# A change to a kernel

A Trainium2 kernel in Tile for eight cores. Each change is traced through the code before it is run; then its result is given, and at the end why.

## The inputs

From the reference program:

~~~python
D_MODEL = 1024
BATCH = 1
SEQ = 1024
DEPTH = 1
CHUNK = 64
Q_BLOCK = 128
N_HEADS_ATTN = 8
HEAD_DIM = 64
V_HEAD_DIM = 2 * HEAD_DIM
QK_WIDTH = N_HEADS_ATTN * 2 * HEAD_DIM
ATTN_WIDTH = N_HEADS_ATTN * V_HEAD_DIM
POOL_WINDOWS = (2, 4, 8, 16)
N_POOL_GROUPS = len(POOL_WINDOWS)
POOL_WIDTH = D_MODEL
POOL_GROUP_WIDTH = POOL_WIDTH // N_POOL_GROUPS
N_BRANCHES = 2
IN_WIDTH = 2 * QK_WIDTH + ATTN_WIDTH + POOL_WIDTH + N_BRANCHES * D_MODEL
D_FF = 4 * D_MODEL
NUM_BUCKETS = 32
MAX_DISTANCE = 128
NORM_EPS = 1e-6
SUBLN_EPS = 1e-5
NEG_INF = -1e30
kernel_name = "chunk_causal_diffattn_pool_gated_hybrid"
_drawn_inputs = setup_float32
def setup_float32(seed: int = 0) -> dict:
    key = jax.random.key(0)
    ks = jax.random.split(key, 20)
    f32 = jnp.float32
    nrm = lambda k, shape, s: jax.random.normal(k, shape, f32) * s
    return {
        "x": nrm(ks[0], (BATCH, SEQ, D_MODEL), 1.0),
        "ln_mix_g": 1.0 + nrm(ks[1], (DEPTH, D_MODEL), 0.02),
        "w_in": nrm(ks[2], (DEPTH, D_MODEL, IN_WIDTH), D_MODEL ** -0.5),
        "rel_bias_table": nrm(ks[3], (NUM_BUCKETS, N_HEADS_ATTN), 0.5),
        "lambda_q1": nrm(ks[4], (DEPTH, HEAD_DIM), 0.1),
        "lambda_k1": nrm(ks[5], (DEPTH, HEAD_DIM), 0.1),
        "lambda_q2": nrm(ks[6], (DEPTH, HEAD_DIM), 0.1),
        "lambda_k2": nrm(ks[7], (DEPTH, HEAD_DIM), 0.1),
        "subln_g": 1.0 + nrm(ks[8], (DEPTH, V_HEAD_DIM), 0.02),
        "w_proj_attn": nrm(ks[9], (DEPTH, ATTN_WIDTH, D_MODEL), ATTN_WIDTH ** -0.5),
        "w_pool_grp": nrm(ks[10], (DEPTH, N_POOL_GROUPS, POOL_GROUP_WIDTH, POOL_GROUP_WIDTH), POOL_GROUP_WIDTH ** -0.5),
        "pool_scale": 1.0 + nrm(ks[11], (DEPTH, POOL_WIDTH), 0.02),
        "w_proj_pool": nrm(ks[12], (DEPTH, POOL_WIDTH, D_MODEL), POOL_WIDTH ** -0.5),
        "w_out": nrm(ks[13], (DEPTH, D_MODEL, D_MODEL), D_MODEL ** -0.5),
        "ln_mlp_g": 1.0 + nrm(ks[14], (DEPTH, D_MODEL), 0.02),
        "w_mlp_up": nrm(ks[15], (DEPTH, D_MODEL, D_FF), D_MODEL ** -0.5),
        "w_mlp_down": nrm(ks[16], (DEPTH, D_FF, D_MODEL), D_FF ** -0.5),
        "ln_final_g": 1.0 + nrm(ks[17], (D_MODEL,), 0.02),
    }
def setup_float32(seed=0):
    import zlib
    import numpy as np
    out = dict(_drawn_inputs(seed))
    spreads = {}
    factors = {'ln_mix_g': 2.938,
     'lambda_k1': 4.504,
     'lambda_q2': 4.8,
     'subln_g': 53.491,
     'pool_scale': 17.472,
     'ln_mlp_g': 10.74,
     'ln_final_g': 8.198}
    for name, (base, spread) in spreads.items():
        noise = np.random.default_rng([zlib.crc32(name.encode()), seed]).standard_normal(out[name].shape)
        drawn = base * np.exp(spread * noise) if base else spread * noise
        out[name] = __import__('jax').numpy.asarray(drawn.astype(out[name].dtype))
    for name, factor in factors.items():
        out[name] = (out[name] * factor).astype(out[name].dtype)
    return out
def setup_inputs():
    return {k: jnp.asarray(v).astype(jnp.bfloat16) for k, v in setup_float32(0).items()}
~~~

## The kernel

This version passes the check below.

~~~python
import math
import numpy as np
import ml_dtypes
from concourse import mybir, bass
from concourse.libnrt import PhysicalAddress, get_dma_mask_from_physical, logical_to_physical_core_id
from concourse.kernels.custom_comms.operand import DstId, remote_transfer
BF = mybir.dt.bfloat16
F32 = mybir.dt.float32
ALU = mybir.AluOpType
ACTF = mybir.ActivationFunctionType
AX = mybir.AxisListType
GR = [list(range(8))]
P = 128
EPS = 1e-6
SUB_EPS = 1e-5
LAM_INIT = 0.8 - 0.6 * math.exp(-0.3 * 0)
def input_shard_spec():
    c = ("core_a", "core_b", "hbm")
    return {"rel_bias_table": (None, c)}
def _bucket(rel):
    nb, max_exact = 16, 8
    out = []
    for r in rel:
        n = abs(int(r))
        b = nb if r > 0 else 0
        if n < max_exact:
            out.append(b + n)
        else:
            v = np.log(np.float32(n) / np.float32(max_exact)) / np.float32(math.log(128 / max_exact)) * np.float32(nb - max_exact)
            out.append(b + min(max_exact + int(np.float32(v)), nb - 1))
    return out
def _onehot():
    rel = [n - 255 for n in range(384)]
    m = np.zeros((32, 384), np.float32)
    for n, b in enumerate(_bucket(rel)):
        m[b, n] += 1.0
        m[15, n] -= 1.0
    return m
def _band():
    t = np.zeros((8, 128, 4, 128), np.float32)
    tp, tt = np.meshgrid(np.arange(128), np.arange(128), indexing="ij")
    eye = np.eye(128, dtype=np.float32)
    for c in range(8):
        w = (2, 4, 8, 16)[c // 2]
        inside = (tt - tp >= 0) & (tt - tp < w)
        t[c, :, 0] = inside / w - eye
        t[c, :, 1] = (tt + 128 - tp < w) / w
        first = inside / np.minimum(tt + 1, w) - eye
        hi = first.astype(ml_dtypes.bfloat16).astype(np.float32)
        t[c, :, 2] = hi
        t[c, :, 3] = first - hi
    return t.reshape(8 * 128, 512).astype(ml_dtypes.bfloat16)
def _cores(arm):
    lg = arm.logical
    me = lg % 8
    node4 = arm.node_id_4 & 1
    phys = [logical_to_physical_core_id(lg - me + r, node4, trn_type="TRN2") for r in range(8)]
    return me, phys
def _a2a(tc, cc, sem, src, dst):
    for arm in tc.SwitchCoreId([mybir.EngineType.Pool], n=256):
        me, phys = _cores(arm)
        masks = [get_dma_mask_from_physical(phys[me], phys[r]) for r in range(8)]
        taken, tr = 0, []
        for r in sorted(range(8), key=lambda r: bin(masks[r]).count("1")):
            free = masks[r] & ~taken
            eng = [e for e in range(16) if free >> e & 1][:2]
            m = sum(1 << e for e in eng)
            taken |= m
            pa = PhysicalAddress.from_phys(phys[r])
            tr.append(remote_transfer(dst_ids=[DstId(rid=pa.rid, pnc=pa.pnc)], dma_engine_mask=m,
                                      remote_sem=cc.sems[sem].sem, src=src[:, r, :], dst=dst[:, me, :]))
        cc.remote_dma_fused(tr)
    cc.wait_inc(cc.sems[sem], 16, acquire=[dst[:]])
def _send0(tc, cc, sem, src, dst, waits=(), done=()):
    for arm in tc.SwitchCoreId([mybir.EngineType.Pool], n=256):
        me, phys = _cores(arm)
        m = get_dma_mask_from_physical(phys[me], phys[0])
        eng = [e for e in range(16) if m >> e & 1][:8]
        pa = PhysicalAddress.from_phys(phys[0])
        cc.remote_dma_fused([remote_transfer(dst_ids=[DstId(rid=pa.rid, pnc=pa.pnc)],
                                             dma_engine_mask=sum(1 << e for e in eng),
                                             remote_sem=cc.sems[sem].sem, src=src, dst=dst(me))],
                            local_sem=cc.sems[-1])
        if me == 0:
            for k, t in waits:
                cc.wait_inc(cc.sems[k], 64, acquire=[t[:]])
        if done:
            cc.wait_inc(cc.sems[-1], 8 * len(done), acquire_for_writing=list(done), block_collective=True)
def kernel(tc, ins, outs):
    nc = tc.nc
    out = outs[0]
    V, S, G, T, SP = nc.vector, nc.scalar, nc.gpsimd, nc.tensor, nc.sync
    ident_d = nc.inline_tensor(np.eye(128).astype(ml_dtypes.bfloat16), name="c_ident")
    flip_d = nc.inline_tensor(np.ascontiguousarray(np.eye(128)[::-1]).astype(ml_dtypes.bfloat16), name="c_flip")
    oh_d = nc.inline_tensor(_onehot().astype(ml_dtypes.bfloat16), name="c_onehot")
    band_d = nc.inline_tensor(_band(), name="c_band")
    x_d = ins["x"][0]
    win_d = ins["w_in"][0].rearrange("(k p) (s c) -> p k s c", p=P, s=6)
    with tc.sbuf_pool(name="keep", bufs=1) as kp, \
         tc.sbuf_pool(name="wts", bufs=13) as wp, \
         tc.sbuf_pool(name="work", bufs=2) as wk, \
         tc.sbuf_pool(name="small", bufs=4) as sp4, \
         tc.psum_pool(name="ps", bufs=2) as pp, \
         nc.allow_non_contiguous_dma(reason="small strided loads"), \
         nc.allow_low_precision(reason="bf16 operands"), \
         tc.manual_schedule():
        early = tc.sbuf_pool(name="early", bufs=1, side="right")
        ep = early.__enter__()
        xt = [ep.tile([P, 1024], BF, name=f"x{i}") for i in range(8)]
        win = [ep.tile([P, 8, P], BF, name=f"win{s}") for s in range(4)]
        wg = ep.tile([P, 8, 256], BF, name="wg")
        ident = kp.tile([P, P], BF, name="ident")
        flip = kp.tile([P, P], BF, name="flip")
        g1 = kp.tile([P, 8], BF, name="g1")
        tab = kp.tile([32, 1], BF, name="tab")
        oh = ep.tile([32, 384], BF, name="oh")
        for i in range(4):
            SP.dma_start(out=xt[i][:], in_=x_d[i * P:(i + 1) * P, :])
        G.dma_start(out=ident[:], in_=ident_d[:, :])
        G.dma_start(out=tab[:], in_=ins["rel_bias_table"][:, :])
        G.dma_start(out=oh[:], in_=oh_d[:, :])
        G.dma_start(out=g1[:], in_=ins["ln_mix_g"][0].rearrange("(k p) -> p k", p=P))
        G.dma_start(out=flip[:], in_=flip_d[:, :])
        pid = SP.partition_id()
        for s in range(3):
            SP.dma_start(out=win[s][:], in_=win_d[:, :, s, bass.ds(pid * P, P)])
        for i in range(4, 8):
            SP.dma_start(out=xt[i][:], in_=x_d[i * P:(i + 1) * P, :])
        warm = wk.tile([P, 1024], BF, name="at")
        V.memset(warm[:], 0.0)
        one = kp.tile([P, 1], F32, name="one")
        V.memset(one[:], 1.0)
        S.activation(out=one[:], in_=one[:], func=ACTF.Exp)
        def heat(n, cols=512):
            wps = pp.tile([P, 512], F32, name="mm")
            for _ in range(n):
                T.matmul(out=wps[:, :cols], lhsT=warm[:, 0:P], rhs=warm[:, :cols], start=True, stop=True)
        heat(12)
        bsb = kp.tile([1, 384], BF, name="bsb")
        hank = kp.tile([P, 256], BF, name="hank")
        bv = bsb[0:1, :]
        hsrc = bass.AP(tensor=bv.tensor, offset=bv.offset, ap=[[bv.ap[0][0], 1], [1, P], [1, 256]])
        def ld_hank():
            bps = pp.tile([P, 384], F32, name="mm")
            T.matmul(out=bps[0:1, :], lhsT=tab[:], rhs=oh[:], start=True, stop=True)
            S.copy(out=bsb[:], in_=bps[0:1, :])
            SP.dma_start(out=hank[:], in_=hsrc)
        mhalf = kp.tile([P, 1], F32, name="mhalf")
        V.memset(mhalf[:], -0.5)
        qz = ep.tile([P, 2, 1024], BF, name="qz")
        V.memset(qz[64:128, 0, :], 0.0)
        V.memset(qz[0:64, 1, :], 0.0)
        hT = ep.tile([P, 8, 1024], BF, name="hT")
        kT = ep.tile([P, 1024], BF, name="kT")
        vt = ep.tile([P, 8, P], BF, name="vt")
        ut = ep.tile([P, 8, P], BF, name="ut")
        ssq = kp.tile([P, 8, 2], F32, name="ssq")
        ms = kp.tile([P, 8], F32, name="ms")
        rs = kp.tile([P, 8], F32, name="rs")
        sqa = wk.tile([P, 1024], BF, name="p0")
        sqv = wk.tile([P, 1024], BF, name="p1")
        def stats(i):
            S.activation(out=sqa[:, 0:512], in_=xt[i][:, 0:512], func=ACTF.Square, scale=1.0 / 32, accum_out=ssq[:, i, 0:1])
            V.scalar_tensor_tensor(out=sqv[:, 0:512], in0=xt[i][:, 512:1024], scalar=1.0 / 1024, in1=xt[i][:, 512:1024], op0=ALU.mult, op1=ALU.mult, accum_out=ssq[:, i, 1:2])
        def rstd(i):
            V.scalar_tensor_tensor(out=ms[:, i:i + 1], in0=ssq[:, i, 0:1], scalar=EPS, in1=ssq[:, i, 1:2], op0=ALU.add, op1=ALU.add)
            G.tensor_tensor(out=rs[:, i:i + 1], in0=ms[:, i:i + 1], in1=mhalf[:], op=ALU.pow)
        def scale_x(i):
            V.tensor_scalar(out=xt[i][:], in0=xt[i][:], scalar1=rs[:, i:i + 1], scalar2=None, op0=ALU.mult)
        def trans(i, act):
            tp = pp.tile([P, 8, P], BF, name="tp")
            for k in range(8):
                T.transpose(out=tp[:, k, :], in_=xt[i][:, k * P:(k + 1) * P], identity=ident[:])
            if act:
                S.copy(out=hT[:, :, i * P:(i + 1) * P], in_=tp[:])
            else:
                V.tensor_copy(out=hT[:, :, i * P:(i + 1) * P], in_=tp[:])
        def fold(eng, w, c, k0=0, k1=8):
            eng.tensor_tensor(out=w[:, k0:k1, :], in0=w[:, k0:k1, :], in1=g1[:, k0:k1].unsqueeze(2).to_broadcast([P, k1 - k0, c]), op=ALU.mult)
        def pj(w, n):
            ps = pp.tile([P, 512], F32, name="mm")
            for k in range(8):
                T.matmul(out=ps[:], lhsT=w[:, k, :], rhs=hT[:, k, n * 512:(n + 1) * 512], start=(k == 0), stop=(k == 7))
            return ps
        def pj_q(n):
            sl = slice(n * 512, (n + 1) * 512)
            ps = pj(win[0], n)
            S.mul(out=qz[0:64, 0, sl], in_=ps[0:64, :], mul=0.125)
            S.mul(out=qz[64:128, 1, sl], in_=ps[64:128, :], mul=0.125)
        def pj_k(n):
            ps = pj(win[1], n)
            S.copy(out=kT[:, n * 512:(n + 1) * 512], in_=ps[:])
        def pj_tok(w, dst, n):
            ps = pp.tile([P, 4, P], F32, name="mm")
            for b in range(4):
                t0 = (n * 4 + b) * P
                for k in range(8):
                    T.matmul(out=ps[:, b, :], lhsT=hT[:, k, t0:t0 + P], rhs=w[:, k, :], start=(k == 0), stop=(k == 7))
            V.tensor_copy(out=dst[:, n * 4:(n + 1) * 4, :], in_=ps[:])
        stats(0)
        rstd(0)
        stats(1)
        rstd(1)
        scale_x(0)
        stats(2)
        rstd(2)
        scale_x(1)
        stats(3)
        trans(0, True)
        heat(1)
        rstd(3)
        scale_x(2)
        trans(1, False)
        scale_x(3)
        ld_hank()
        lamv = ep.tile([P, 4, 64], BF, name="lamv")
        for j, n in enumerate(("lambda_q1", "lambda_k1", "lambda_q2", "lambda_k2")):
            SP.dma_start(out=lamv[:, j, :], in_=ins[n][0].partition_broadcast(P))
        gsub = kp.tile([P, 1], BF, name="gsub")
        SP.dma_start(out=gsub[:], in_=ins["subln_g"][0].rearrange("(p o) -> p o", o=1))
        SP.dma_start(out=win[3][:], in_=win_d[:, :, 3, bass.ds(pid * P, P)])
        SP.dma_start(out=wg[:], in_=ins["w_in"][0].rearrange("(k p) c -> p k c", p=P)[:, :, bass.ds(pid * 256 + 4096, 256)])
        band = ep.tile([P, 4, P], BF, name="band")
        SP.dma_start(out=band[:], in_=band_d[bass.ds(pid * P, P), :].rearrange("p (a t) -> p a t", a=4))
        psc = kp.tile([P, 8], BF, name="psc")
        SP.dma_start(out=psc[:], in_=ins["pool_scale"][0].rearrange("(k p) -> p k", p=P))
        gm = kp.tile([P, 8], BF, name="gm")
        SP.dma_start(out=gm[:], in_=ins["ln_mlp_g"][0].rearrange("(k p) -> p k", p=P))
        wgrp = kp.tile([P, 4, 2, 256], BF, name="wgrp")
        SP.dma_start(out=wgrp[:], in_=ins["w_pool_grp"][0].rearrange("g (h p) d -> p g h d", p=P))
        xo = kp.tile([P, 1024], BF, name="xo")
        SP.dma_start(out=xo[:], in_=x_d[bass.ds(pid * P, P), :])
        gf = kp.tile([P, 1024], BF, name="gf")
        SP.dma_start(out=gf[:], in_=ins["ln_final_g"][:].partition_broadcast(P))
        def ld_cols(ap, j):
            return ap.rearrange("(k p) c -> p k c", p=P)[:, :, j * 512:(j + 1) * 512], [8, 512]
        def ld_rows(ap, j):
            return ap.rearrange("(k p) c -> p k c", p=P)[:, j * 4:(j + 1) * 4, :], [4, 1024]
        views = ([ld_cols(ins["w_proj_pool"][0], j) for j in range(2)] + [ld_cols(ins["w_proj_attn"][0], j) for j in range(2)]
                 + [ld_cols(ins["w_out"][0], j) for j in range(2)] + [ld_cols(ins["w_mlp_up"][0], j) for j in range(8)]
                 + [ld_rows(ins["w_mlp_down"][0], j) for j in range(8)])
        big = []
        def load(upto):
            first = len(big)
            for view, shape in views[first:upto]:
                t = wp.tile([P] + shape, BF, name="big")
                if first and len(big) == first:
                    G.memset(t[:, 0, 0:2], 0.0)
                SP.dma_start(out=t[:], in_=view)
                big.append(t)
        load(6)
        fold(G, win[0], P, 0, 4)
        fold(G, win[0], P, 4, 8)
        trans(2, True)
        heat(1)
        trans(3, False)
        fold(V, win[1], P)
        fold(G, win[2], P)
        for i in (4, 5):
            stats(i)
            rstd(i)
        pj_q(0)
        scale_x(4)
        scale_x(5)
        for i in (6, 7):
            stats(i)
            rstd(i)
        pj_k(0)
        trans(4, True)
        trans(5, False)
        lt = ep.tile([P, 64], F32, name="lt")
        ls = kp.tile([P, 2], F32, name="ls")
        for j in range(2):
            V.scalar_tensor_tensor(out=lt[:], in0=lamv[:, 2 * j, :], scalar=1.0, in1=lamv[:, 2 * j + 1, :], op0=ALU.mult, op1=ALU.mult, accum_out=ls[:, j:j + 1])
        V.memset(hank[64:128, 192:256], -1e30)
        le = kp.tile([P, 2], F32, name="le")
        S.activation(out=le[:], in_=ls[:], func=ACTF.Exp)
        scale_x(6)
        scale_x(7)
        pj_tok(win[2], vt, 0)
        fold(G, win[3], P)
        fold(G, wg, 256)
        nlam = kp.tile([P, 1], F32, name="nlam")
        V.scalar_tensor_tensor(out=nlam[:], in0=le[:, 1:2], scalar=-LAM_INIT, in1=le[:, 0:1], op0=ALU.add, op1=ALU.subtract)
        gsubf = kp.tile([P, 1], F32, name="gsubf")
        V.tensor_scalar(out=gsubf[:], in0=gsub[:], scalar1=1.0 - LAM_INIT, scalar2=None, op0=ALU.mult)
        srcz = kp.tile([P, 8, P], BF, name="srcz")
        dstz = kp.tile([P, 8, P], BF, name="dstz")
        srcg = kp.tile([P, 8, 256], BF, name="srcg")
        dstg = kp.tile([P, 8, 256], BF, name="dstg")
        oT = kp.tile([P, 8, P], BF, name="oT")
        def half_T(w, n, evac):
            box = []
            def u0():
                box.append(pp.tile([P, 512], F32, name="mm"))
                for k in range(4):
                    T.matmul(out=box[0][:], lhsT=w[:, k, :], rhs=hT[:, k, n * 512:(n + 1) * 512], start=(k == 0), stop=False)
            def u1():
                for k in range(4, 8):
                    T.matmul(out=box[0][:], lhsT=w[:, k, :], rhs=hT[:, k, n * 512:(n + 1) * 512], start=False, stop=(k == 7))
                return lambda: evac(box[0], n)
            return [u0, u1]
        def half_tok(w, dst, n):
            box = []
            def part(b0):
                for b in (b0, b0 + 1):
                    t0 = (n * 4 + b) * P
                    for k in range(8):
                        T.matmul(out=box[0][:, b, :], lhsT=hT[:, k, t0:t0 + P], rhs=w[:, k, :], start=(k == 0), stop=(k == 7))
            def u0():
                box.append(pp.tile([P, 4, P], F32, name="mm"))
                part(0)
            def u1():
                part(2)
                return lambda: S.copy(out=dst[:, n * 4:(n + 1) * 4, :], in_=box[0][:])
            return [u0, u1]
        def ev_q(ps, n):
            sl = slice(n * 512, (n + 1) * 512)
            S.mul(out=qz[0:64, 0, sl], in_=ps[0:64, :], mul=0.125)
            S.mul(out=qz[64:128, 1, sl], in_=ps[64:128, :], mul=0.125)
        def ev_k(ps, n):
            S.copy(out=kT[:, n * 512:(n + 1) * 512], in_=ps[:])
        def ev_g(j):
            def ev(ps, n):
                S.activation(out=srcg[:, n * 4:(n + 1) * 4, j * P:(j + 1) * P], in_=ps[:].rearrange("p (b t) -> p b t", t=P), func=ACTF.Tanh, scale=0.5)
            return ev
        def pj_z(n):
            def u():
                ps = pp.tile([P, 4, P], F32, name="mm")
                for b in range(4):
                    t = n * 4 + b
                    mats = [(t, 2), (t, 3)] if t == 0 else [(t, 0), (t - 1, 1)]
                    for e, (tb, m) in enumerate(mats):
                        T.matmul(out=ps[:, b, :], lhsT=ut[:, tb, :], rhs=band[:, m, :], start=(e == 0), stop=(e == 1))
                return lambda: S.copy(out=srcz[:, n * 4:(n + 1) * 4, :], in_=ps[:])
            return [u]
        zz = kp.tile([P, 8, P], BF, name="zz")
        def grp(h):
            def u():
                ps = pp.tile([P, 4, P], F32, name="mm")
                for q in range(4):
                    g, d = 2 * h + q // 2, q % 2
                    for e in range(2):
                        T.matmul(out=ps[:, q, :], lhsT=wgrp[:, g, e, d * P:(d + 1) * P], rhs=dstz[:, 2 * g + e, :], start=(e == 0), stop=(e == 1))
                return lambda: V.tensor_tensor(out=zz[:, 4 * h:4 * h + 4, :], in0=ps[:], in1=psc[:, 4 * h:4 * h + 4].unsqueeze(2).to_broadcast([P, 4, P]), op=ALU.mult)
            return [u]
        def gated(dst, h, ps, r0):
            V.scalar_tensor_tensor(out=dst.rearrange("p (a j) t -> p a (j t)", j=2), in0=dstg[:, r0 + 2 * h:r0 + 2 + 2 * h, :], scalar=1.0,
                                   in1=ps[:].rearrange("p (a j) t -> p a (j t)", j=2), op0=ALU.add, op1=ALU.mult)
        pmx = {}
        def half_P(h):
            def u0():
                pmx[h] = pp.tile([P, 4, P], F32, name="mm")
                proj_half(big[h], zz, pmx[h], 0, 2)
            def u1():
                proj_half(big[h], zz, pmx[h], 2, 4)
            return [u0, u1]
        def proj_half(w, rhs, ps, b0=0, b1=4):
            for b in range(b0, b1):
                for k in range(8):
                    T.matmul(out=ps[:, b, :], lhsT=w[:, k, b * P:(b + 1) * P], rhs=rhs[:, k, :], start=(k == 0), stop=(k == 7))
        oR = kp.tile([P, 8, P], BF, name="oR")
        coll = tc.collective(replica_groups=GR, shared_outs=[dstz[:], dstg[:], oR[:]], sems=3)
        cc = coll.__enter__()
        st = {}
        def qk(i, c):
            L = (i + 1) * P
            if c == 0:
                st[i] = dict(nm=sp4.tile([P, 2], F32, name="nm"), l=sp4.tile([P, 2], F32, name="lsum"), p=[None, None])
            s = st[i]
            sp = pp.tile([P, 1024], F32, name="S")
            b0 = max(0, (i - 1) * P)
            for n0 in range(0, L, 512):
                n1 = min(n0 + 512, L)
                lo, hi = max(n0, b0), n1
                has_b = hi > lo
                T.matmul(out=sp[:, n0:n1], lhsT=qz[:, c, i * P:(i + 1) * P], rhs=kT[:, n0:n1], start=True, stop=not has_b)
                if has_b:
                    h0 = lo - (i - 1) * P
                    T.matmul(out=sp[:, lo:hi], lhsT=flip[:], rhs=hank[:, h0:h0 + hi - lo], start=False, stop=True)
            V.tensor_reduce(out=s["nm"][:, c:c + 1], in_=sp[:, :L], op=ALU.max, axis=AX.X, negate=True)
            s["p"][c] = pt = wk.tile([P, 1024], BF, name=f"p{c}")
            def ex():
                S.activation(out=pt[:, :L], in_=sp[:, :L], func=ACTF.Exp, bias=s["nm"][:, c:c + 1], accum_out=s["l"][:, c:c + 1])
            return ex
        def combine(i):
            s, L = st[i], (i + 1) * P
            r1 = sp4.tile([P, 1], F32, name="r1")
            V.reciprocal(out=r1[:], in_=s["l"][:, 1:2])
            sc = sp4.tile([P, 1], F32, name="sc")
            V.scalar_tensor_tensor(out=sc[:], in0=r1[:], scalar=nlam[:], in1=s["l"][:, 0:1], op0=ALU.mult, op1=ALU.mult)
            s["a"] = at = wk.tile([P, 1024], BF, name="at")
            V.scalar_tensor_tensor(out=at[:, :L], in0=s["p"][1][:, :L], scalar=sc[:], in1=s["p"][0][:, :L], op0=ALU.mult, op1=ALU.add)
        def turn(i):
            s = st[i]
            tp = pp.tile([P, 8, P], BF, name="tp")
            for j in range(i + 1):
                T.transpose(out=tp[:, j, :], in_=s["a"][:, j * P:(j + 1) * P], identity=ident[:])
            s["aT"] = aT = wk.tile([P, 8, P], BF, name="aT")
            S.copy(out=aT[:, :i + 1, :], in_=tp[:, :i + 1, :])
        def pv(i):
            s = st[i]
            op = pp.tile([P, P], F32, name="tp")
            for j in range(i + 1):
                T.matmul(out=op[:], lhsT=s["aT"][:, j, :], rhs=vt[:, j, :], start=(j == 0), stop=(j == i))
            s["oss"] = oss = sp4.tile([P, 1], F32, name="oss")
            oj = wk.tile([P, P], BF, name="oj")
            S.activation(out=oj[:], in_=op[:], func=ACTF.Square, accum_out=oss[:])
            s["op"] = op
        def onrm(i):
            s, oss = st[i], st[i]["oss"]
            e2 = sp4.tile([P, 1], F32, name="e2")
            V.tensor_scalar(out=e2[:], in0=s["l"][:, 0:1], scalar1=s["l"][:, 0:1], scalar2=SUB_EPS, op0=ALU.mult, op1=ALU.mult)
            om = sp4.tile([P, 1], F32, name="om")
            V.scalar_tensor_tensor(out=om[:], in0=oss[:], scalar=1.0 / P, in1=e2[:], op0=ALU.mult, op1=ALU.add)
            orr = sp4.tile([P, 1], F32, name="orr")
            G.tensor_tensor(out=orr[:], in0=om[:], in1=mhalf[:], op=ALU.pow)
            s["orr"] = orr
        def onorm(i):
            s = st[i]
            s["on"] = on = sp4.tile([P, P], BF, name="on")
            V.tensor_scalar(out=on[:], in0=s["op"][:], scalar1=s["orr"][:], scalar2=None, op0=ALU.mult)
        def oturn(i):
            s = st[i]
            tp2 = pp.tile([P, P], BF, name="tp")
            T.transpose(out=tp2[:], in_=s["on"][:], identity=ident[:])
            S.mul(out=oT[:, i, :], in_=tp2[:], mul=gsubf[:])
        units = (half_T(win[0], 1, ev_q) + half_T(win[1], 1, ev_k) + half_tok(win[2], vt, 1) + half_tok(win[3], ut, 0) + half_tok(win[3], ut, 1)
                 + half_T(wg[:, :, 0:P], 0, ev_g(0)) + pj_z(0) + pj_z(1) + half_T(wg[:, :, 0:P], 1, ev_g(0))
                 + half_T(wg[:, :, P:2 * P], 0, ev_g(1)) + half_T(wg[:, :, P:2 * P], 1, ev_g(1)))
        units += grp(0) + grp(1)
        units2 = half_P(0) + half_P(1)
        plan = {0: (2, 1), 1: (2, 1), 2: (2, 1), 3: (2, 1), 7: (2, 2), 6: (2, 1), 5: (1, 2)}
        def fill(n):
            ev = []
            for _ in range(n):
                e = units.pop(0)()
                if e:
                    ev.append(e)
            return ev
        order = (0, 1, 2, 3, 7, 6, 5, 4)
        qk(0, 0)()
        qk(0, 1)()
        trans(6, True)
        trans(7, False)
        for pos, i in enumerate(order[:7]):
            n = order[pos + 1]
            prev = order[pos - 1] if pos > 0 else None
            prev2 = order[pos - 2] if pos > 1 else None
            if prev2 is not None:
                onorm(prev2)
            combine(i)
            ex0 = qk(n, 0)
            if prev2 is not None:
                oturn(prev2)
            ex0()
            ev = fill(plan[i][0])
            ex1 = qk(n, 1)
            turn(i)
            for e in ev:
                e()
            if prev is not None:
                pv(prev)
            ex1()
            if i == 7:
                _a2a(tc, cc, 0, srcz, dstz)
                load(11)
            ev = fill(plan[i][1])
            if prev is not None:
                onrm(prev)
            if i == 5:
                _a2a(tc, cc, 1, srcg, dstg)
                load(12)
            for e in ev:
                e()
        assert not units
        onorm(6)
        combine(4)
        oturn(6)
        turn(4)
        pv(5)
        units2[0]()
        onrm(5)
        pv(4)
        onorm(5)
        onrm(4)
        units2[1]()
        oturn(5)
        early.__exit__(None, None, None)
        lpool = tc.sbuf_pool(name="late", bufs=1, side="right", reuse_waits="tile")
        lp = lpool.__enter__()
        m1 = lp.tile([P, 8, P], F32, name="m1")
        onorm(4)
        oturn(4)
        _a2a(tc, cc, 2, oT, oR)
        coll.__exit__(None, None, None)
        load(22)
        units2[2]()
        units2[3]()
        gated(m1[:, 0:4, :], 0, pmx[0], 4)
        gated(m1[:, 4:8, :], 1, pmx[1], 4)
        hps = pp.tile([P, 512], F32, name="S")
        for _ in range(8):
            T.matmul(out=hps[:], lhsT=ident[:], rhs=zz[:, 0:4, :], start=True, stop=True)
        m2 = lp.tile([P, 8, P], F32, name="m2")
        mT = lp.tile([P, 8, P], BF, name="mT")
        for h in range(2):
            hs = slice(4 * h, 4 * h + 4)
            ps = pp.tile([P, 4, P], F32, name="mm")
            proj_half(big[2 + h], oR, ps)
            gated(m2[:, hs, :], h, ps, 0)
            V.tensor_tensor(out=mT[:, hs, :], in0=m2[:, hs, :], in1=m1[:, hs, :], op=ALU.add)
        x2 = lp.tile([P, 1024], F32, name="x2")
        x2b = lp.tile([P, 1024], BF, name="x2b")
        ss2 = kp.tile([P, 2], F32, name="ss2")
        h2T = lp.tile([P, 8, P], BF, name="h2T")
        sj = lp.tile([P, 1024], BF, name="sj")
        xp = [pp.tile([P, 512], F32, name="S") for _ in range(2)]
        for h in range(2):
            for k in range(4):
                T.matmul(out=xp[h][:], lhsT=mT[:, k, :], rhs=big[4 + h][:, k, :], start=(k == 0), stop=False)
        for h in range(2):
            for k in range(4, 8):
                T.matmul(out=xp[h][:], lhsT=mT[:, k, :], rhs=big[4 + h][:, k, :], start=False, stop=(k == 7))
        for h in range(2):
            hs = slice(h * 512, (h + 1) * 512)
            V.scalar_tensor_tensor(out=x2b[:, hs], in0=xp[h][:], scalar=0.5, in1=xo[:, hs], op0=ALU.mult, op1=ALU.add)
        for h in range(2):
            tp = pp.tile([P, 4, P], BF, name="tp")
            for k in range(4):
                T.transpose(out=tp[:, k, :], in_=x2b[:, (4 * h + k) * P:(4 * h + k + 1) * P], identity=ident[:])
            V.tensor_tensor(out=h2T[:, 4 * h:4 * h + 4, :], in0=tp[:], in1=gm[:, 4 * h:4 * h + 4].unsqueeze(2).to_broadcast([P, 4, P]), op=ALU.mult)
        for h in range(2):
            hs = slice(h * 512, (h + 1) * 512)
            V.scalar_tensor_tensor(out=x2[:, hs], in0=xp[h][:], scalar=0.5, in1=xo[:, hs], op0=ALU.mult, op1=ALU.add)
        actT = lp.tile([P, 32, P], BF, name="actT")
        def up(f, ps, k0, k1):
            for b in range(4):
                for k in range(k0, k1):
                    T.matmul(out=ps[:, b, :], lhsT=big[6 + f][:, k, b * P:(b + 1) * P], rhs=h2T[:, k, :], start=(k == 0 and b == 0), stop=(k == 7), skip_group_check=True)
        def act(f, ps):
            rl = wk.tile([P, 4, P], F32, name="p0")
            S.activation(out=rl[:], in_=ps[:], func=ACTF.Relu)
            V.tensor_tensor(out=actT[:, f * 4:f * 4 + 4, :], in0=rl[:], in1=rl[:], op=ALU.mult)
        ups = [pp.tile([P, 4, P], F32, name="mm") for _ in range(2)]
        for f in range(2):
            up(f, ups[f], 0, 4)
        for f in range(2):
            up(f, ups[f], 4, 8)
            act(f, ups[f])
        for h in range(2):
            hs = slice(h * 512, (h + 1) * 512)
            S.activation(out=sj[:, hs], in_=x2[:, hs], func=ACTF.Square, accum_out=ss2[:, h:h + 1])
        sm = kp.tile([P, 1], F32, name="sm")
        V.tensor_tensor(out=sm[:], in0=ss2[:, 0:1], in1=ss2[:, 1:2], op=ALU.add)
        sm2 = kp.tile([P, 1], F32, name="sm2")
        V.tensor_scalar(out=sm2[:], in0=sm[:], scalar1=1.0 / 1024, scalar2=EPS, op0=ALU.mult, op1=ALU.add)
        r2 = kp.tile([P, 1], F32, name="r2")
        V.reciprocal(out=r2[:], in_=sm2[:])
        for f in range(2, 8):
            ps = pp.tile([P, 4, P], F32, name="mm")
            up(f, ps, 0, 8)
            act(f, ps)
        fin = lp.tile([P, 8, 1024], BF, name="fin")
        G.memset(fin[:], 0.0)
        rr = lp.tile([P, 8, 1], F32, name="rr")
        G.memset(rr[:], 0.0)
        yd = [pp.tile([P, 512], F32, name="S") for _ in range(2)]
        yl = pp.tile([P, 256], F32, name="mm")
        pieces = [(yd[0][:], 0, 512), (yd[1][:, 0:256], 512, 768), (yl[:], 768, 1024)]
        def down(fb, p):
            acc, c0, c1 = pieces[p]
            T.matmul(out=acc, lhsT=actT[:, fb, :], rhs=big[14 + fb // 4][:, fb % 4, c0:c1], start=(fb == 0), stop=(fb == 31))
        for fb in range(16):
            for p in range(3):
                down(fb, p)
        for p in range(3):
            for fb in range(16, 32):
                down(fb, p)
        x3 = lp.tile([P, 1024], F32, name="x3")
        x3g = lp.tile([P, 1024], BF, name="x3g")
        ss3 = kp.tile([P, 4], F32, name="ss3")
        sm3 = kp.tile([P, 1], F32, name="sm3")
        sm4 = kp.tile([P, 1], F32, name="sm4")
        r3 = kp.tile([P, 1], F32, name="r3")
        with tc.collective(replica_groups=GR, shared_outs=[fin[:], rr[:]], sems=5) as cc:
            for p, (acc, c0, c1) in enumerate(pieces):
                V.scalar_tensor_tensor(out=x3[:, c0:c1], in0=acc, scalar=r2[:], in1=x2[:, c0:c1], op0=ALU.mult, op1=ALU.add)
                S.activation(out=sj[:, c0:c1], in_=x3[:, c0:c1], func=ACTF.Square, scale=1.0 / 32, accum_out=ss3[:, p:p + 1])
                V.tensor_tensor(out=x3g[:, c0:c1], in0=x3[:, c0:c1], in1=gf[:, c0:c1], op=ALU.mult)
                if p == 1:
                    V.scalar_tensor_tensor(out=sm3[:], in0=ss3[:, 0:1], scalar=EPS, in1=ss3[:, 1:2], op0=ALU.add, op1=ALU.add)
                _send0(tc, cc, p, x3g[:, c0:c1], lambda me, c0=c0, c1=c1: fin[:, me, c0:c1])
            V.tensor_tensor(out=sm4[:], in0=sm3[:], in1=ss3[:, 2:3], op=ALU.add)
            G.tensor_tensor(out=r3[:], in0=sm4[:], in1=mhalf[:], op=ALU.pow)
            _send0(tc, cc, 3, r3[:], lambda me: rr[:, me, :], [(0, fin), (1, fin), (2, fin), (3, rr)],
                   [x3g[:, 0:512], x3g[:, 512:768], x3g[:, 768:1024], r3[:]])
        for r in range(8):
            V.tensor_scalar(out=fin[:, r, :], in0=fin[:, r, :], scalar1=rr[:, r, :], scalar2=None, op0=ALU.mult)
            SP.dma_start(out=out[0][r * P:(r + 1) * P, :], in_=fin[:, r, :])
        lpool.__exit__(None, None, None)
~~~

## The check

Each version is built for the chip and then run in the instruction-level simulator with its race detector on. The run must end, and the outputs must be finite and agree with the reference within bounds. A version can fail by a data race, a semaphore race, a deadlock, NaN or inf, wrong values, a read of memory that it has not written, or a refusal by the build. The simulator fills memory that was never written with NaN and refuses most reads of bytes that still belong to an earlier tile. Tile gives a tile its slot at its first write; tiles of one tag take their slots in the order in which the code first writes them, while other ready work may be reordered; a deadlock over slots is found when the kernel is built.

## Change 1, to the kernel above

~~~diff
--- before.py
+++ after.py
@@ -365,10 +365,9 @@
         st = {}
         def qk(i, c):
             L = (i + 1) * P
-            if c == 0:
-                st[i] = dict(nm=sp4.tile([P, 2], F32, name="nm"), l=sp4.tile([P, 2], F32, name="lsum"), p=[None, None])
-            s = st[i]
-            sp = pp.tile([P, 1024], F32, name="S")
+            if i not in st:
+                st[i] = dict(nm=sp4.tile([P, 2], F32, name="nm"), l=sp4.tile([P, 2], F32, name="lsum"), p=[None, None], s=[None, None])
+            sp = st[i]["s"][c] = pp.tile([P, 1024], F32, name="S")
             b0 = max(0, (i - 1) * P)
             for n0 in range(0, L, 512):
                 n1 = min(n0 + 512, L)
@@ -378,11 +377,13 @@
                 if has_b:
                     h0 = lo - (i - 1) * P
                     T.matmul(out=sp[:, lo:hi], lhsT=flip[:], rhs=hank[:, h0:h0 + hi - lo], start=False, stop=True)
-            V.tensor_reduce(out=s["nm"][:, c:c + 1], in_=sp[:, :L], op=ALU.max, axis=AX.X, negate=True)
+        def mx(i, c):
+            s = st[i]
+            V.tensor_reduce(out=s["nm"][:, c:c + 1], in_=s["s"][c][:, :(i + 1) * P], op=ALU.max, axis=AX.X, negate=True)
+        def ex(i, c):
+            s, L = st[i], (i + 1) * P
             s["p"][c] = pt = wk.tile([P, 1024], BF, name=f"p{c}")
-            def ex():
-                S.activation(out=pt[:, :L], in_=sp[:, :L], func=ACTF.Exp, bias=s["nm"][:, c:c + 1], accum_out=s["l"][:, c:c + 1])
-            return ex
+            S.activation(out=pt[:, :L], in_=s["s"][c][:, :L], func=ACTF.Exp, bias=s["nm"][:, c:c + 1], accum_out=s["l"][:, c:c + 1])
         def combine(i):
             s, L = st[i], (i + 1) * P
             r1 = sp4.tile([P, 1], F32, name="r1")
@@ -396,17 +397,22 @@
             tp = pp.tile([P, 8, P], BF, name="tp")
             for j in range(i + 1):
                 T.transpose(out=tp[:, j, :], in_=s["a"][:, j * P:(j + 1) * P], identity=ident[:])
+            s["tp"] = tp
+        def ev_aT(i):
+            s = st[i]
             s["aT"] = aT = wk.tile([P, 8, P], BF, name="aT")
-            S.copy(out=aT[:, :i + 1, :], in_=tp[:, :i + 1, :])
+            S.copy(out=aT[:, :i + 1, :], in_=s["tp"][:, :i + 1, :])
         def pv(i):
             s = st[i]
             op = pp.tile([P, P], F32, name="tp")
             for j in range(i + 1):
                 T.matmul(out=op[:], lhsT=s["aT"][:, j, :], rhs=vt[:, j, :], start=(j == 0), stop=(j == i))
+            s["op"] = op
+        def osq(i):
+            s = st[i]
             s["oss"] = oss = sp4.tile([P, 1], F32, name="oss")
             oj = wk.tile([P, P], BF, name="oj")
-            S.activation(out=oj[:], in_=op[:], func=ACTF.Square, accum_out=oss[:])
-            s["op"] = op
+            S.activation(out=oj[:], in_=s["op"][:], func=ACTF.Square, accum_out=oss[:])
         def onrm(i):
             s, oss = st[i], st[i]["oss"]
             e2 = sp4.tile([P, 1], F32, name="e2")
@@ -425,12 +431,12 @@
             tp2 = pp.tile([P, P], BF, name="tp")
             T.transpose(out=tp2[:], in_=s["on"][:], identity=ident[:])
             S.mul(out=oT[:, i, :], in_=tp2[:], mul=gsubf[:])
-        units = (half_T(win[0], 1, ev_q) + half_T(win[1], 1, ev_k) + half_tok(win[2], vt, 1) + half_tok(win[3], ut, 0) + half_tok(win[3], ut, 1)
-                 + half_T(wg[:, :, 0:P], 0, ev_g(0)) + pj_z(0) + pj_z(1) + half_T(wg[:, :, 0:P], 1, ev_g(0))
+        units = (half_T(win[0], 1, ev_q) + half_T(win[1], 1, ev_k) + half_tok(win[2], vt, 1) + half_tok(win[3], ut, 1)
+                 + pj_z(0) + pj_z(1) + half_T(wg[:, :, 0:P], 0, ev_g(0)) + half_T(wg[:, :, 0:P], 1, ev_g(0))
                  + half_T(wg[:, :, P:2 * P], 0, ev_g(1)) + half_T(wg[:, :, P:2 * P], 1, ev_g(1)))
         units += grp(0) + grp(1)
         units2 = half_P(0) + half_P(1)
-        plan = {0: (2, 1), 1: (2, 1), 2: (2, 1), 3: (2, 1), 7: (2, 2), 6: (2, 1), 5: (1, 2)}
+        plan = {1: 4, 2: 3, 3: 4, 7: 3, 6: 2, 5: 2, 4: 2}
         def fill(n):
             ev = []
             for _ in range(n):
@@ -438,60 +444,78 @@
                 if e:
                     ev.append(e)
             return ev
-        order = (0, 1, 2, 3, 7, 6, 5, 4)
-        qk(0, 0)()
-        qk(0, 1)()
+        order = (1, 2, 3, 7, 6, 5, 4, 0)
+        qk(1, 0)
+        qk(1, 1)
+        mx(1, 0)
+        mx(1, 1)
+        ex(1, 0)
+        ex(1, 1)
         trans(6, True)
         trans(7, False)
+        qk(2, 0)
+        mx(2, 0)
+        uu = half_tok(win[3], ut, 0)
+        uu[0]()
+        late = [uu[1]()]
         for pos, i in enumerate(order[:7]):
             n = order[pos + 1]
+            n2 = order[pos + 2] if pos < 6 else None
             prev = order[pos - 1] if pos > 0 else None
-            prev2 = order[pos - 2] if pos > 1 else None
-            if prev2 is not None:
-                onorm(prev2)
-            combine(i)
-            ex0 = qk(n, 0)
-            if prev2 is not None:
-                oturn(prev2)
-            ex0()
-            ev = fill(plan[i][0])
-            ex1 = qk(n, 1)
-            turn(i)
-            for e in ev:
-                e()
+            ex(n, 0)
+            qk(n, 1)
             if prev is not None:
                 pv(prev)
-            ex1()
+                osq(prev)
+            for e in late:
+                e()
+            if n2 is not None:
+                qk(n2, 0)
+            combine(i)
+            if prev is not None:
+                onrm(prev)
+            mx(n, 1)
+            turn(i)
+            ev_aT(i)
+            ex(n, 1)
+            if prev is not None:
+                onorm(prev)
             if i == 7:
                 _a2a(tc, cc, 0, srcz, dstz)
                 load(11)
-            ev = fill(plan[i][1])
-            if prev is not None:
-                onrm(prev)
-            if i == 5:
+            if i == 4:
                 _a2a(tc, cc, 1, srcg, dstg)
                 load(12)
-            for e in ev:
+            if n2 is not None:
+                mx(n2, 0)
+            ev = fill(plan[i])
+            if prev is not None:
+                oturn(prev)
+            late = ev[-1:]
+            for e in ev[:-1]:
                 e()
         assert not units
-        onorm(6)
-        combine(4)
-        oturn(6)
-        turn(4)
-        pv(5)
+        pv(4)
+        osq(4)
+        combine(0)
+        onrm(4)
+        turn(0)
+        ev_aT(0)
+        for e in late:
+            e()
         units2[0]()
-        onrm(5)
-        pv(4)
-        onorm(5)
-        onrm(4)
+        onorm(4)
+        pv(0)
+        osq(0)
+        onrm(0)
+        oturn(4)
         units2[1]()
-        oturn(5)
+        onorm(0)
+        oturn(0)
         early.__exit__(None, None, None)
         lpool = tc.sbuf_pool(name="late", bufs=1, side="right", reuse_waits="tile")
         lp = lpool.__enter__()
         m1 = lp.tile([P, 8, P], F32, name="m1")
-        onorm(4)
-        oturn(4)
         _a2a(tc, cc, 2, oT, oR)
         coll.__exit__(None, None, None)
         load(22)
~~~

### Trace

1. The diff, hunk by hunk.
- `qk` now only issues score matmuls into PSUM tag "S". It stores the tile in `st[i]["s"][c]`, and `st[i]` is created on first use.
- `mx` (VectorE max) and `ex` (ScalarE Exp, tags p0/p1) become separate functions.
- `turn` keeps its "tp" tile, and `ev_aT` copies it to "aT". `pv` keeps `op`, and `osq` squares it.
- `units` drops the two `half_tok(win[3], ut, 0)` units and moves `pj_z(0)`, `pj_z(1)` ahead of the first gate half.
- `plan` holds one count per position, and `order` becomes (1, 2, 3, 7, 6, 5, 4, 0).
- The prologue issues `qk(1,*)`, `qk(2,0)` and `half_tok(win[3], ut, 0)`, with that copy left in `late`.
- The loop body is reordered. The last evacuation of each `fill` goes to `late` and runs in the next trip.
- The tail handles 4 and 0 in place of 5 and 4, and `onorm`/`oturn` leave the late-pool block.

2. Names and counts. `st[i]` has nm, l, p, s before `mx` and `ex` use them, and `s["tp"]` and `s["op"]` are set by `turn` and `pv` before their readers. Units: q 2, k 2, vt 2, ut(1) 2, z 2, gates 8, grp 2, which makes 20. Plan: 4+3+4+3+2+2+2 = 20, so `assert not units` holds.

3. PSUM space. "S" is 4 KiB x 2 = 4 banks, "mm" 2 banks, "tp" 2 banks: 8 in all, as before.

4. "S" slots. Do three live score tiles ever meet? S(1,0), S(1,1) are followed by `ex(1,0)`, `ex(1,1)`, and then `qk(2,0)` takes the first slot. Trip 0: `ex(2,0)`, `qk(2,1)` in S(1,1)'s slot, then `qk(3,0)` in S(2,0)'s slot, whose readers `mx(2,0)` and `ex(2,0)` stand earlier. `ex(2,1)` follows before trip 1's `qk(3,1)`. A middle trip, i=7: `ex(6,0)`, `qk(6,1)` after `ex(7,1)`, then `qk(5,0)` after `ex(6,0)`. Last trip: n2 is None. Each third tile follows the Exp that frees its slot.

5. "tp" slots. Trip 0: `turn(1)` reuses the slot of `trans(6)`, already copied out. Trip 1: `pv(1)` takes `trans(7)`'s slot, `turn(2)` takes `turn(1)`'s after `ev_aT(1)`, and `oturn(1)` takes `op(1)`'s after `onorm(1)`. Tail: `pv(4)`, `turn(0)`, `pv(0)` after `ev_aT(0)`, then `oturn(4)` after `onorm(4)`. None waits on later code.

6. kT and qz for tokens 512 to 1023. Their first reader is `qk(7,0)`, at trip i=2 through n2=7. Trip 0 fills q,q,k,k, runs `ev_q` and leaves `ev_k` in `late`. Trip 1 runs `late` before `qk(n2, 0)`. Both halves are written in time.

7. vt second half. Trip 1 fills vt u0, vt u1, ut(1) u0. The vt copy sits in `late`, runs in trip 2, and `pv(7)` comes at the trip i=6. That order is sound.

8. "mm" slots up to trip 1. Call them A and B, with uu (ut half 0) in B and the earlier `pj_tok` in A. Trip 0: `late` copies uu, q takes A, k takes B; `ev_q` then frees A. Trip 1: `late` runs `ev_k`, freeing B; vt takes A, ut(1) takes B at u0. The vt copy goes to `late`. State at trip 1's end: A held by vt, B by a half-finished ut(1).

9. Trip 2, i=3, `plan[3]` = 4. `late` copies vt, so A is free. `fill` runs four units with no evacuation in between, because `e = units.pop(0)()` is only appended to `ev`:
- ut(1) u1 finishes in B and returns the copy to `ut[:, 4:8, :]`;
- `pj_z(0)` allocates an mm tile and takes A; it reads ut blocks 0 to 3, written by uu's copy;
- `pj_z(1)` allocates an mm tile, with A held by z(0) and B by ut(1);
- the gate's u0 allocates a fourth.
The evacuations run afterwards, through `for e in ev[:-1]: e()`.

10. Does `pj_z(1)` read what it needs? With n=1, b runs over t = 4..7, and `lhsT=ut[:, tb, :]` reads ut blocks 3 to 7. Blocks 4 to 7 are written only by `S.copy(out=dst[:, n * 4:(n + 1) * 4, :], in_=box[0][:])` of the ut(1) unit, which at this moment waits in `ev`. So the matmuls stand in the code ahead of the only write of blocks 4 to 7. Dependencies follow code order: the copy becomes a write after a read and must wait for z(1)'s matmuls. No wait makes the matmuls follow the copy.

11. Can z(1) get a slot? B is freed by the ut(1) copy, which by step 10 waits for z(1)'s reads of ut. If z(1) takes B, the loop is closed: z(1) waits for the copy, the copy waits for z(1). A is freed by z(0)'s copy into srcz, also on ScalarE and written after the ut(1) copy. The Trainium skill's PSUM page calls the ScalarE queue strict FIFO, so with the written order z(0)'s copy stands behind the blocked ut(1) copy and A is not freed either.

12. Does reordering escape? Only if z(0)'s copy were hoisted ahead of the ut(1) copy and z(1) given A. The code is inside `tc.manual_schedule()`, whose body is not printed; its name suggests that the written order is kept. With such a hoist z(1) would read ut blocks 4 to 7, never written: a read of memory that it has not written. Either branch fails.

13. Remaining places. srcz: z(1)'s copy would be in `late` of trip 2 and run before `_a2a(tc, cc, 0, ...)` in trip i=7. srcg: the last gate evacuation runs as `late` in trip i=4 before `_a2a(tc, cc, 1, ...)`. grp(1)'s evacuation precedes `units2[0]()`, which reads all of zz. `oT` columns 4 and 0 are written before exchange 2. Later fills open at most two tiles beyond the evacuated ones: trip i=7 has the gate's u1 plus one new tile, after z(1)'s copy has run.

14. Weighing. The fault is certain on every schedule: trip i=3 issues ut(1)'s last half, z(0), z(1) and a gate half with no copy between. In the written order z(1) waits for an mm slot whose release waits for z(1). That cycle is met at the build, before any simulated read, so the forecast is a deadlock over slots. The unwritten ut blocks are the second possibility.

Verdict before the run: it deadlocks (chance of passing: 3 in 100).

### Result

The version deadlocked.

~~~text
concourse.bass_interp.DeadlockException: Deadlock detected!
Tile mm_691 (needed by I-692, InstMatmult from kernel.py::334) is waiting for a slot of tag 'mm' (without tag= or offset=, a tile's tag is its name) of pool 'ps' (bufs=2); all of that tag's slots are held by mm_601, mm_682.
If the tiles on a line above must be live at the same time, raise bufs= for their tag or give some of them another tag.
Core 0, ins I-693, InstMatmult from kernel.py::334 deadlocked waiting for instruction I-692, InstMatmult from kernel.py::334 to start in instruction I-693
Core 0, ins I-694, InstMatmult from kernel.py::334 deadlocked waiting for instruction I-693, InstMatmult from kernel.py::334 to start in instruction I-694
Core 0, ins I-698, InstMatmult from kernel.py::334 deadlocked waiting for instruction I-693, InstMatmult from kernels/tile_own_1
~~~

## Trying a fix

Steps 9 to 11 found it. By the tile and instruction numbers, mm_601 is likely ut(1), mm_682 z(0), and mm_691 with I-692 z(1). Each copy must precede the next unit, so the repair belongs in `fill`; a new slot would leave `ut` unwritten.

~~~diff
--- before.py
+++ after.py
@@ -441,4 +441,6 @@
             ev = []
             for _ in range(n):
+                while ev:
+                    ev.pop(0)()
                 e = units.pop(0)()
                 if e:
~~~

At i=3 the ut(1) copy now precedes both z units, and each z copy frees its slot before the next mm tile. Every fill then opens at most one tile beyond a pending one. The unit count stays 20, a final copy still goes to `late`, and srcz and srcg are written before their exchanges. Recounted S, tp and p0/p1 slots fit. A race hidden behind the build deadlock remains the main risk. Chance of passing: 88 in 100.

The patched version passed the check.

The run confirms that one flush before each unit removes the deadlock; the patched version was not run on a chip. It adds more order than needed. "Each copy must precede the next unit" is too strong: the ut(1) copy need only precede `pj_z(1)`, not `pj_z(0)`. "A final copy still goes to `late`" fails at `i` = 2 and 3, whose last unit returns none; the postponement of the vt copy and of z(1)'s copy is lost. `ev[:-1]` is now always empty.

## Why change 1 failed

The rule comes from the code's order and the two slots of "mm" that the message reports: a producer that reads a block must stand after the copy that writes it, and one that needs a slot cannot get it if every copy that frees one waits, directly or behind another copy, for that producer.

In the kernel before change 1 `half_tok(win[3], ut, 1)` is evacuated in the trip `i` = 3, and both `pj_z` units run in the trip `i` = 7.

On a chip. The build stops while the instructions are being ordered, so no program exists and nothing reaches a chip.

The trace in hindsight. The forecast before change 1's run was right. Steps 9 to 11 decided it, and they hold. Step 12 leaned on the unprinted `tc.manual_schedule()` and guessed from its name; the result shows that no reordering freed a slot in this build. The unwritten `ut` read was never reached. The patched version does not have it, because the copy is written before `pj_z(1)`.

To carry over. When evacuations are collected and emitted after several producers of one PSUM tag, list the tiles opened before the first evacuation against the tag's bufs. Check too whether any of those producers reads what a postponed evacuation writes.
